# A change to a kernel

A Trainium2 kernel in Tile. Each change is traced through the code before it is run; then its result is given, and at the end why.

## The inputs

From the reference program:

~~~python
D_MODEL = 1024
BATCH = 1
SEQ = 256
DEPTH = 2
DEC_BATCH = 1
DEC_SEQ = 1024
PAST_LEN = 512
GRID_W = 64
MIX_W = D_MODEL
ATT_W = MIX_W // 2
SSM_W = MIX_W - ATT_W
N_HEADS = 4
D_V = ATT_W // N_HEADS
D_SUB = D_V // 2
ROPE_AXIS = D_SUB // 2
ROPE_THETA = 10000.0
Q_BLOCK = 128
SSM_CH = 16
SSM_GROUPS = SSM_W // SSM_CH
SSM_P = 64
D_FF = 2 * D_MODEL
CONV_W = 3
N_MOD = 6
EPS = 1e-6
kernel_name = 'hybrid_diffattn_s5_dit_step'
~~~

The reference program's inputs, by name, type and shape:

~~~text
x_prompt: float32 [1, 256, 1024]
x_sample: float32 [1, 1024, 1024]
cache_k: float32 [1, 2, 512, 4, 2, 64]
cache_v: float32 [1, 2, 512, 4, 128]
state_ssm: float32 [1, 2, 2, 32, 64, 2]
c: float32 [1, 1024]
c_ctx: float32 [1024]
w_mod: float32 [2, 1024, 6144]
b_mod: float32 [2, 6144]
g_norm1: float32 [2, 1024]
w_in: float32 [2, 1024, 2048]
q_norm: float32 [2, 64]
k_norm: float32 [2, 64]
lambda_q1: float32 [2, 64]
lambda_k1: float32 [2, 64]
lambda_q2: float32 [2, 64]
lambda_k2: float32 [2, 64]
subln_g: float32 [2, 128]
ssm_lambda_re: float32 [2, 2, 32, 64]
ssm_lambda_im: float32 [2, 2, 32, 64]
ssm_log_step: float32 [2, 2, 32]
ssm_b_re: float32 [2, 2, 32, 64, 16]
ssm_b_im: float32 [2, 2, 32, 64, 16]
ssm_c_re: float32 [2, 2, 32, 16, 64]
ssm_c_im: float32 [2, 2, 32, 16, 64]
ssm_d: float32 [2, 512]
w_glu: float32 [2, 512, 512]
b_glu: float32 [2, 512]
w_out: float32 [2, 1024, 1024]
g_norm2: float32 [2, 1024]
w_up: float32 [2, 1024, 4096]
conv_w: float32 [2, 3, 4096]
conv_b: float32 [2, 4096]
w_down: float32 [2, 2048, 1024]
~~~

## The kernel

This version passes the check below. Parts that the changes do not touch are left out, as marked.

~~~python
import contextlib
import itertools
import math
from contextlib import ExitStack
import concourse.bass as bass
import concourse.tile as tile
from concourse import mybir
from concourse._compat import with_exitstack
from concourse.masks import make_identity
F32 = mybir.dt.float32
F32R = mybir.dt.float32r
I32 = mybir.dt.int32
AF = mybir.ActivationFunctionType
ALU = mybir.AluOpType
AX = mybir.AxisListType
PSUM = bass.MemoryType.PSUM
DRAM = bass.MemoryType.DRAM
P = 128
D = 1024
KT = 8
NL = 1024
NC = 256
N = NL + NC
CH = ((0, 512, 0), (512, 512, 0), (1024, 256, 1))
GR = ((1, 2), (0,))
GC = ((512, N), (0, 512))
DEPTH = 2
H = 4
FF = 2048
EPS = 1e-6
# ... lines 31 to 37 stand in the diff
        dst = TAPS[name]
        nc.sync.dma_start(dst, ap.bitcast(F32) if ap.dtype == F32R else ap)
def dram(ap, off, pat):
    return bass.AP(tensor=ap.tensor, offset=ap.offset + off, ap=pat)
def f32(ap):
    return ap.bitcast(F32)
class with_bufs:
    def __init__(self, pool, **bufs):
        self.pool, self.bufs = pool, bufs
    def tile(self, shape, dt, tag, name, bufs=None):
        return self.pool.tile(shape, dt, tag=tag, bufs=bufs or self.bufs[tag], name=name)
class Carve:
    def __init__(self, get, size):
        self.get, self.size, self.cur, self.used, self.tags = get, size, None, 0, {}
    def tile(self, shape, dt, tag, bufs, name):
        n = math.prod(shape[1:])
        if tag not in self.tags:
            if self.cur is None or self.used + n > self.size:
                self.cur, self.used = self.get(), 0
            self.tags[tag] = self.cur[:, self.used:self.used + n]
            self.used += n
        ap = self.tags[tag] if dt == F32 else self.tags[tag].bitcast(dt)
        dims = "abcd"[:len(shape) - 1]
        if len(dims) == 1:
            return ap
        return ap.rearrange(f"p ({' '.join(dims)}) -> p {' '.join(dims)}", **dict(zip(dims, shape[1:])))
class Kern:
    def __init__(self, ctx, tc, a):
        self.tc, self.nc, self.a = tc, tc.nc, a
        self.ctx = ctx
        pool = lambda name, bufs, **kw: ctx.enter_context(tc.tile_pool(name=name, bufs=bufs, **kw))
        self.cst = pool("cst", 1)
        self.dp = pool("dp", 1, space=DRAM)
        self.psp, self.ptags, self.alias = None, {}, {}
        self.wp = pool("wp", 8)
        self.ap_ = pool("ap", 16)
        self.nm = 0
    def name(self, s):
        self.nm += 1
        return f"{s}_{self.nm}"
    def psum(self, alias=None, **tags):
        st = ExitStack()
        old = self.psp, self.ptags, self.alias
        self.psp = st.enter_context(self.tc.tile_pool(name=self.name("ps"), bufs=1, space=PSUM, reuse_waits="tile"))
        self.ptags, self.alias = tags, alias or {}
        def restore():
            self.psp, self.ptags, self.alias = old
        st.callback(restore)
        return st
    def bank(self, s="b"):
        tag = self.alias.get(s, s if s in self.ptags else "b")
        return self.psp.tile([P, 512], F32, tag=tag, bufs=self.ptags[tag], name=self.name(s))
    def A(self, s, dt=F32, pool=None, tag="A", cols=N):
        return (pool or self.ap_).tile([P, cols], dt, tag=tag, name=self.name(s))
    def raw(self, s="raw"):
        return self.wp.tile([P, 1024], F32, tag="raw", bufs=3, name=self.name(s))
    def split(self, src, eng_hi="act", eng_lo="pool", n=1024):
        nc = self.nc
        hi = self.wp.tile([P, 1024], F32R, tag="w", name=self.name("wh"))
        lo = self.wp.tile([P, 1024], F32R, tag="w", name=self.name("wl"))
        if eng_hi == "act":
            nc.scalar.copy(hi[:, :n], src[:, :n])
        else:
            nc.vector.tensor_copy(hi[:, :n], src[:, :n])
        if eng_lo == "pool":
            nc.gpsimd.tensor_tensor(lo[:, :n], src[:, :n], f32(hi)[:, :n], op=ALU.subtract)
        else:
            nc.vector.tensor_tensor(lo[:, :n], src[:, :n], f32(hi)[:, :n], op=ALU.subtract)
        return hi, lo
# ... lines 107 to 120 left out
    def sincos(self, pool, sn, cs, ang, n, tag):
# ... lines 122 to 128 left out
        v.tensor_scalar(k, k, MAGIC, None, op0=ALU.subtract)
# ... lines 130 to 137 left out
        v.scalar_tensor_tensor(sn, sn, 1.0, r, op0=ALU.add, op1=ALU.mult)
        v.tensor_scalar(cs, z, -1.0 / 3628800, None, op0=ALU.mult)
        for c in (1.0 / 40320, -1.0 / 720, 1.0 / 24, -0.5):
            v.scalar_tensor_tensor(cs, cs, c, z, op0=ALU.add, op1=ALU.mult)
        v.tensor_scalar(cs, cs, 1.0, None, op0=ALU.add)
        for _ in range(2):
# ... lines 144 to 162 stand in the diff
        make_identity(nc, self.ident)
        self.ones = cst.tile([P, 1], F32, name="ones")
        nc.vector.memset(self.ones, 1.0)
        self.zero = cst.tile([P, 1], F32, name="zero")
        nc.vector.memset(self.zero, 0.0)
        self.mhalf = cst.tile([P, 1], F32, name="mhalf")
        nc.vector.memset(self.mhalf, -0.5)
    def setup(self):
        nc, a, cst = self.nc, self.a, self.cst
        t = self.A("vab")
# ... lines 173 to 178 left out
        for nm, r0, n in (("g_norm1", 0, 8), ("g_norm2", 8, 8), ("b_mod", 16, 48), ("b_glu", 64, 4), ("conv_b", 68, 32)):
            nc.sync.dma_start(va[r0:r0 + n], row(a[nm]))
        nc.sync.dma_start(vb[0:96], a["conv_w"].rearrange("l w (r c) -> (w r) l c", c=P))
        nc.sync.dma_start(vb[96:97], row(a["subln_g"]))
        pb = self.bank()
        for l in range(DEPTH):
            nc.tensor.transpose(pb[:, l * P:(l + 1) * P], va[:, l], self.ident)
            nc.tensor.transpose(pb[:, (2 + l) * P:(3 + l) * P], vb[:, l], self.ident)
        V = cst.tile([P, 4, P], F32, name="V")
        nc.vector.tensor_copy(V, pb.rearrange("p (a b) -> p a b", a=4))
        self.VA, self.VB = [V[:, 0], V[:, 1]], [V[:, 2], V[:, 3]]
        tiles = lambda nm, n: [cst.tile([P, n, 2], F32, name=f"{nm}{l}") for l in range(DEPTH)]
        self.mod, self.A1, self.A2 = tiles("mod", 48), tiles("A1_", 8), tiles("A2_", 8)
# ... lines 192 to 196 left out
    def lambdas(self):
        nc, a, cst = self.nc, self.a, self.cst
# ... lines 199 to 207 left out
        self.nlam = cst.tile([P, 2], F32, name="nlam")
        self.subg = cst.tile([P, 2], F32, name="subg")
# ... lines 210 to 214 left out
    def mods(self, l, rounds):
        nc = self.nc
        for r in rounds:
            pb = self.bank("mod")
# ... lines 219 to 248 left out
        ss, sq = self.cst.tile([P, 10], F32, name="ss"), self.A("sq")
        xs, xp = a["x_sample"], a["x_prompt"]
# ... lines 251 to 272 left out
            t = self.wp.tile([P, 1024], F32, tag="raw", bufs=3, name=self.name("yn"))
# ... lines 274 to 287 left out
    def norm(self, pool, x, gr, A, B, hh, hl, tags=("T",), r=None):
        nc, v = self.nc, self.nc.vector
        c0, c1 = GC[gr]
# ... lines 291 to 304 left out
        rb = []
# ... lines 306 to 325 left out
    def column_sums(self, sq):
        ms, n = self.bank("ms"), sq.shape[1] // P
        for i in range(n):
            self.nc.tensor.matmul(ms[:, i:i + 1], sq[:, i * P:(i + 1) * P], self.ones, start=True, stop=True)
        return ms[:, 0:n]
# ... lines 331 to 334 left out
    def mm(self, wh, wl, wcol, kts, rh, rl, banks, gr=None, first=True, last=True):
        nc = self.nc
        for gr in (0, 1) if gr is None else (gr,):
            for n, (wk, k) in enumerate(kts):
                for p, (w, r) in enumerate(((wh, rh), (wh, rl), (wl, rh))):
                    for j in GR[gr]:
                        c0, cw, _ = CH[j]
                        nc.tensor.matmul(banks[j][:, 0:cw], w[:, wcol(wk):wcol(wk) + P], r[k][:, c0:c0 + cw],
                                         start=first and n == 0 and p == 0, stop=last and n == len(kts) - 1 and p == 2)
# ... lines 344 to 351 left out
        for _ in norm:
# ... lines 353 to 358 left out
    def wtile(self, w, col, kts=KT, row=0):
        t = self.raw()
        self.last_w = self.nc.sync.dma_start(t.rearrange("p (k c) -> p k c", k=kts),
                               w[row:row + kts * P, col:col + 1024 // kts].rearrange("(k p) c -> p k c", p=P))
        return t
# ... lines 364 to 456 left out
    def s5_setup(self, dst, tmp):
# ... lines 458 to 465 left out
        pb = self.bank("s5t")
        idm = self.ident[0:M, 0:M]
        st = ld[0:M, 256:512].rearrange("r (p e) -> r p e", e=2)
        for i, src in enumerate((ld[0:M, 0:128], ld[0:M, 128:256], st[:, :, 0], st[:, :, 1])):
# ... lines 470 to 473 left out
        for l, S in enumerate(dst):
# ... lines 475 to 530 left out
        for l, S in enumerate(dst):
# ... lines 532 to 553 left out
            Y, X = S["Y"], S["X"]
# ... lines 555 to 571 left out
        S, tiles = {}, []
# ... lines 573 to 583 left out
    def s5(self, pool, l, S, u_d, y_d, kt_d, new_ssm):
# ... lines 585 to 590 left out
        LE, LW, Bb, X, Y, mu, h0, h0s = (S[k] for k in ("LE", "LW", "Bb", "X", "Y", "mu", "h0", "h0s"))
# ... lines 592 to 684 left out
        def states(pr, E, WT, TP, U, tb, dec):
            Z, Q = t("Z", (2, 2, 160), 1), t("Q", (2, 2, 160), 1)
# ... lines 687 to 721 left out
            nc.scalar.copy(Hs[:, :, 1, 32], h0s[:, 1, gp])
            return Hs
        def outputs(pr, Hs, E, WT, TP, U, tb, dec):
            py = self.bank("y")
            for j in range(2):
                o = slice(j * 160, (j + 1) * 160)
# ... lines 728 to 731 left out
            nc.scalar.copy(ys, py[:, 0:320].rearrange("p (j c) -> p j c", j=2))
            for j in range(2):
                o = (2 * pr + j) * 16 * N
                nc.sync.dma_start(dram(y_d, o, [[128, 8], [N, 16], [1, 128]]), ys[:, j, 0:128])
                nc.sync.dma_start(dram(y_d, o + NL, [[32, 8], [N, 16], [1, 32]]), ys[:, j, 128:160])
        p = kernels(0, *prep(0))
        yield
        for pr in range(16):
            Hs = states(pr, *p)
            yield
            nxt = prep(pr + 1) if pr < 15 else None
            yield
            outputs(pr, Hs, *p)
            yield
            if nxt:
# ... lines 747 to 753 stand in the diff
            zm = self.A("z")
            nc.sync.dma_start(zm[:, 0:NL].rearrange("p (t c) -> p t c", t=8), dram(y_d, m * P * N + 896, [[N, P], [-128, 8], [1, 128]]))
            nc.sync.dma_start(zm[:, NL:N].rearrange("p (t c) -> p t c", t=8), dram(y_d, m * P * N + NL + 224, [[N, P], [-32, 8], [1, 32]]))
            nc.scalar.activation(zm, zm, AF.Gelu_apprx_tanh)
            h, lo = self.A("zh", F32R), self.A("zl", F32R)
            v.tensor_copy(h, zm)
            v.tensor_tensor(lo, zm, f32(h), op=ALU.subtract)
            z.append(zm)
            zh.append(h)
            zl.append(lo)
            yield
# ... lines 765 to 830 stand in the diff
                 "v": lambda h: a["cache_v"][0, l, :, h].rearrange("(i p) d -> p i d", p=P)}
        def load(src, n):
            t = pool.tile([P, 512], F32, tag="nat", bufs=3, name=self.name("nat"))
            nc.sync.dma_start(t[:, 0:n * P].rearrange("p (i c) -> p i c", c=P), src)
            return t
        def tr(t, n):
# ... lines 837 to 859 stand in the diff
            g.tensor_tensor(r2[0:64, o], x[64:128], f32(r2)[64:128, o], op=ALU.subtract)
        class Head:
# ... lines 862 to 868 stand in the diff
            s.VX = pool.tile([P, 512], F32, tag="vx", bufs=2, name=self.name("vx"))
            qt = lambda n: self.wp.tile([P, 1024], F32R, tag="w", name=self.name(n))
# ... lines 871 to 1012 stand in the diff
        nc, v = self.nc, self.nc.vector
        w = [self.VB[l][:, i * 32 + m:i * 32 + m + 1] for i in range(3)]
        for j, (c0, cw, s) in enumerate(CH):
            nc.scalar.activation(z[:, c0:c0 + cw], b[j][:, 0:cw], AF.Identity, bias=self.VA[l][:, 68 + m:69 + m], scale=w[1])
        def add(o0, n, bk, i0, wt):
            v.scalar_tensor_tensor(z[:, o0:o0 + n], b[bk][:, i0:i0 + n], wt, z[:, o0:o0 + n], op0=ALU.mult, op1=ALU.add)
# ... lines 1019 to 1030 left out
    def ffn(self, pool, l, x, hh, hl, norm, after):
        nc, v = self.nc, self.nc.vector
        def make(m):
            return self.split(self.wtile(self.a["w_up"][l], m * P)) + ({},)
        def use(m, st, gr):
            wh, wl, b = st
            b.update(self.banks("up", gr))
# ... lines 1038 to 1060 left out
        PR = dict(pool=pool, tag="PR")
        first = []
        ms = (16, 0, 17)
        self.staggered(3, lambda i: make(ms[i]), lambda i, st, gr: use(ms[i], st, gr) or (gr and first.append(st)), norm)
        prev = None
        for g in range(8):
# ... lines 1067 to 1076 left out
            if g < 7:
                prev = cur
        W = [[wdown(g, dq) for dq in range(2)] for g in (6, 7)]
        for gr in range(2):
# ... lines 1081 to 1093 left out
def tile_backbone(ctx: ExitStack, tc: tile.TileContext, a: dict, outs: list):
    nc = tc.nc
    y_prompt, y_sample, new_k, new_v, new_ssm = outs
    K = Kern(ctx, tc, a)
    SQ = [K.dp.tile([N, 512], F32, name=f"{s}_d{l}") for l in range(DEPTH) for s in "qkv"]
    region = lambda nm, **kw: tc.tile_pool(name=nm, bufs=1, reuse_waits="tile", **kw)
    x_d = [K.dp.tile([KT, P, N], F32, name=f"x_d{l}") for l in range(DEPTH)]
# ... lines 1101 to 1103 left out
    R = r3.enter_context(region("r3"))
    X = lambda: [R.tile([P, N], F32, tag="X", bufs=8, name=K.name("x")) for _ in range(KT)]
    x = X()
    RT = with_bufs(R, T=3, PR=4)
    ps = K.psum(b=8)
    K.constants()
    K.setup()
    ss = K.load_x(x)
    get = lambda pool: lambda n, nm: pool.tile([P, n], F32, tag=nm, bufs=1, name=K.name(nm))
    S0, _ = K.s5_views(get(R1P))
    S1, tiles1 = K.s5_views(lambda n, nm: K.A(nm))
    setup = K.s5_setup((S0, S1), Carve(lambda: K.A("s5w"), N))
    next(setup)
    for _ in K.mods(0, [0]):
        pass
    r = K.rms(ss, 10)
    next(setup, None)
    s5_d = K.dp.tile([P, sum(n for _, n in tiles1)], F32, name="s5_d")
# ... lines 1122 to 1125 left out
    K.lambdas()
    n1 = lambda gr, l, r=None: K.norm(RT, x, gr, K.A1[l], K.mod[l][:, 0:8, :], hh, hl, r=r)
    hh, hl = [], []
    for _ in n1(0, 0, r[:, 4:10]):
        pass
    for l in range(DEPTH):
# ... lines 1132 to 1138 stand in the diff
            for d in range(KT):
                nc.sync.dma_start(x_d[l][d], x[d])
        r3.close()
        if l:
            r1p = ExitStack()
            R1P = r1p.enter_context(region(f"r1p_{l}"))
            S0, tiles = K.s5_views(get(R1P))
            o = 0
            for t, n in tiles:
                nc.gpsimd.dma_start(t[:, 0:n], s5_d[:, o:o + n])
                o += n
        K.tabp = r1p.enter_context(region(f"r1q_{l}"))
        tables = K.rope_tables(K.tabp, l, "k", nc.gpsimd)
        ps.close()
        with region(f"r1_{l}") as R1, K.psum(b=3, si=2, y=1, kt=1, mod=1, alias=dict(ct="kt", wt="kt")):
            if True:
                weave(K.qkv(R1, l, hh, hl, tables, q_d, k_d, v_d, new_k, new_v), 30,
                      (K.s5(R1, l, S0, u_d, y_d, kt_d, new_ssm), 65, 26),
# ... lines 1157 to 1164 stand in the diff
        R = r3.enter_context(region(f"r3_{l}"))
        RT = with_bufs(R, T=3, PR=4)
        for _ in range(4):
            K.A("pr", pool=RT, tag="PR")
        X = lambda: [R.tile([P, N], F32, tag="X", bufs=8, name=K.name("x")) for _ in range(KT)]
# ... lines 1170 to 1187 stand in the diff
        hh, hl = [], []
        after = n1(0, l + 1) if l + 1 < DEPTH else K.store_x(x, y_prompt, y_sample, 0)
        K.ffn(RT, l, x, h2, l2, g1, after)
        for _ in after:
            pass
    for _ in K.store_x(x, y_prompt, y_sample, 1):
        pass
    ps.close()
    r3.close()
def weave(main, n, *others):
    done = [0] * len(others)
    for i in range(n):
        for j, (g, steps, over) in enumerate(others):
            while done[j] < min(steps, -(-(i + 1) * steps // over)):
                next(g, None)
                done[j] += 1
        next(main, None)
    for g in (main,) + tuple(o[0] for o in others):
        for _ in g:
            pass
def rope_constants():
    import numpy as np
    n = np.arange(NL)
    inv = (1.0 / (np.float32(10000.0) ** (np.arange(16, dtype=np.float32) / np.float32(16)))).astype(np.float32)
    out = np.zeros((NL, 2, 2, 2, 16), np.float32)
# ... lines 1213 to 1235 left out
~~~

## The check

Each version is built for the chip and then run in the instruction-level simulator with its race detector on. The run must end, and the outputs must be finite and agree with the reference within bounds. A version can fail by a data race, a semaphore race, a deadlock, NaN or inf, wrong values, a read of memory that it has not written, or a refusal by the build. The simulator fills memory that was never written with NaN and refuses most reads of bytes that still belong to an earlier tile. Tile gives a tile its slot at its first write; tiles of one tag take their slots in the order in which the code first writes them, while other ready work may be reordered; a deadlock over slots is found when the kernel is built.

## Change 1, to the kernel above

~~~diff
--- before.py
+++ after.py
@@ -31,7 +31,14 @@
 MAGIC = 12582912.0
 TAPS = None
 E0B = 5
-ATT_ORDER = (0, 1, 2, 3, 8, 9, 4, 5, 6, 7)
+FPOS = True
+LAG = 1
+BGS = ((0, 1, 4, 5, 8, 9, 12, 13), (0, 4, 8, 12), (0, 4, 8, 12), (0, 3, 4, 5, 7, 8, 10, 11, 12, 14), ())
+LATE = True
+PLAN = ({2: "c", 3: "c", 5: "c", 6: "p", 7: "p", 10: "p", 11: "p", 14: "p", 15: "p"},) + 2 * (
+    {1: "c", 2: "c", 3: "p", 5: "c", 6: "fp", 7: "p", 9: "f", 10: "p", 11: "p", 13: "f", 14: "p", 15: "f"},) + (
+    {1: "c", 2: "c", 5: "c", 6: "f", 9: "f", 13: "f", 15: "f"}, {0: "f", 1: "f"})
+CTX_AT, FIN_AT, RA, AVN, AVK, PIPE = 2, 2, 3, (1,1,1), 0, False
 TCKW = dict(schedule_with_timeline_sim=True)
 def tap(nc, name, ap):
     if TAPS is not None and name in TAPS:
@@ -144,19 +151,32 @@
             v.tensor_tensor(z, sn, sn, op=ALU.mult)
             v.scalar_tensor_tensor(sn, sn, 2.0, cs, op0=ALU.mult, op1=ALU.mult)
             v.tensor_scalar(cs, z, -2.0, 1.0, op0=ALU.mult, op1=ALU.add)
-    def rsqrt(self, pool, v, n, tag, eng="pool"):
+    def rsqrt(self, pool, v, n, tag, eng="dve"):
+        y = pool.tile([P, 10], F32, tag=f"{tag}y", bufs=2, name=self.name(tag))[:, 0:n]
+        for _ in self.rsqrt_steps(pool, y, v, n, tag, eng):
+            pass
+        return y
+    def rsqrt_steps(self, pool, y, v, n, tag, eng="dve"):
         nc = self.nc
-        t = lambda s: pool.tile([P, 10], F32, tag=f"{tag}{s}", bufs=2, name=self.name(tag))[:, 0:n]
-        y, w = t("y"), t("w")
-        if eng == "pool":
-            nc.gpsimd.tensor_tensor(y, v, self.mhalf[:, 0:1].to_broadcast([P, n]), op=ALU.pow)
+        w = pool.tile([P, 10], F32, tag=f"{tag}w", bufs=2, name=self.name(tag))[:, 0:n]
+        steps = 1
+        if eng == "dve":
+            i = pool.tile([P, 10], I32, tag=f"{tag}i", bufs=2, name=self.name(tag))[:, 0:n]
+            nc.vector.tensor_scalar(i, v.bitcast(I32), 1, None, op0=ALU.logical_shift_right)
+            yield
+            nc.vector.tensor_scalar(y.bitcast(I32), i, -1.0, 1597463007.0, op0=ALU.mult, op1=ALU.add)
+            yield
+            steps = 3
         else:
             nc.scalar.activation(w, v, AF.Sqrt)
             nc.vector.reciprocal(y, w)
-        nc.vector.tensor_tensor(w, y, y, op=ALU.mult)
-        nc.vector.scalar_tensor_tensor(w, w, -0.5, v, op0=ALU.mult, op1=ALU.mult)
-        nc.vector.scalar_tensor_tensor(y, w, 1.5, y, op0=ALU.add, op1=ALU.mult)
-        return y
+        for _ in range(steps):
+            nc.vector.tensor_tensor(w, y, y, op=ALU.mult)
+            yield
+            nc.vector.scalar_tensor_tensor(w, w, -0.5, v, op0=ALU.mult, op1=ALU.mult)
+            yield
+            nc.vector.scalar_tensor_tensor(y, w, 1.5, y, op0=ALU.add, op1=ALU.mult)
+            yield
     def constants(self):
         nc, cst = self.nc, self.cst
         self.ident = cst.tile([P, P], F32, name="ident")
@@ -747,7 +767,7 @@
                 p = kernels(pr + 1, *nxt)
             yield
         nc.sync.dma_start(dram(new_ssm, l * 8192, [[2, 128], [256, 32], [1, 2]]), FS)
-    def glu(self, pool, l, y_d, o_d):
+    def glu(self, pool, l, y_d, o_d, out):
         nc, v = self.nc, self.nc.vector
         z, zh, zl = [], [], []
         for m in range(4):
@@ -765,66 +785,78 @@
         for m2 in range(2):
             wh, wl = self.split(self.wtile(self.a["w_glu"][l], m2 * 256, kts=4))
             for m in (2 * m2, 2 * m2 + 1):
-                big = self.psp.tile([P, 1024], F32, tag="S2", bufs=2, name=self.name("glu"))
-                b = [big[:, 0:512], big[:, 512:1024], self.bank("glu")]
+                b = [self.bank("glu") for _ in CH]
                 self.mm(wh, wl, lambda k: k * 256 + (m % 2) * P, [(k, k) for k in range(4)], zh, zl, b)
                 for j, (c0, cw, s) in enumerate(CH):
                     sg = pool.tile([P, 512], F32, tag="at", bufs=3, name=self.name("sg"))
                     nc.scalar.activation(sg[:, 0:cw], b[j][:, 0:cw], AF.Sigmoid, bias=self.VA[l][:, 64 + m:65 + m])
                     v.tensor_tensor(z[m][:, c0:c0 + cw], sg[:, 0:cw], z[m][:, c0:c0 + cw], op=ALU.mult)
-                nc.sync.dma_start(o_d[m], z[m])
-                yield
-    def exps(self, pool, banks, e0):
+                nc.sync.dma_start(o_d[:, m // 2, m % 2], z[m][:, 0:512])
+                yield
+        S = [self.A("o", F32R) for _ in range(5)]
+        for m in range(4):
+            h1, l1, h2, l2 = S[m][:, 0:512], S[m][:, 512:1024], S[m][:, 1024:1280], S[4][:, m * 256:(m + 1) * 256]
+            for h, lo, c in ((h1, l1, slice(512, 1024)), (h2, l2, slice(1024, N))):
+                nc.scalar.copy(h, z[m][:, c])
+                v.tensor_tensor(lo, z[m][:, c], f32(h), op=ALU.subtract)
+            out.append({1: (h1, l1), 2: (h2, l2)})
+            yield
+    def w_ssm(self, l, x_d, o_d, og):
         nc, v = self.nc, self.nc.vector
-        s = lambda tag, n: pool.tile([P, n], F32, tag=tag, bufs=4, name=self.name(tag))
-        e1 = pool.tile([P, 1536], F32, tag="e1", bufs=2, name=self.name("e1"))
-        rs = s("rs", 2)
-        for i, (bs, e) in enumerate(zip(banks, (e0, e1))):
-            two = len(bs) > 1
-            bs = list(enumerate(bs))[::-1]
-            mx, ac = s("mx", 3), s("ac", 2) if two else rs[:, i:i + 1]
-            for j, (b, c0, w) in bs:
-                v.tensor_reduce(mx[:, j:j + 1], b, axis=AX.X, op=ALU.max, negate=True)
-            if two:
-                v.tensor_tensor(mx[:, 2:3], mx[:, 0:1], mx[:, 1:2], op=ALU.min)
-            for j, (b, c0, w) in bs:
-                nc.scalar.activation(e[:, c0:c0 + w], b, AF.Exp, bias=mx[:, 2:3] if two else mx[:, 0:1], accum_out=ac[:, j:j + 1])
-            if two:
-                v.tensor_tensor(rs[:, i:i + 1], ac[:, 0:1], ac[:, 1:2], op=ALU.add)
-        return e1, rs
-    def combine(self, pool, l, e0, e1, rs, nk, r0):
-        nc, v = self.nc, self.nc.vector
-        cf = pool.tile([P, 2], F32, tag="cf", bufs=4, name=self.name("cf"))
-        v.reciprocal(cf[:, 0:1], rs[:, 1:2])
-        v.scalar_tensor_tensor(cf[:, 1:2], rs[:, 0:1], self.nlam[:, l:l + 1], cf[:, 0:1], op0=ALU.mult, op1=ALU.mult)
-        for c0 in range(0, nk, 512):
-            c = slice(c0, min(c0 + 512, nk))
-            v.scalar_tensor_tensor(e0[:, c], e1[:, c], cf[:, 1:2], e0[:, c], op0=ALU.mult, op1=ALU.add)
-        nc.gpsimd.tensor_copy(r0, rs[:, 0:1])
-    def av(self, pool, es, vs, out):
-        nc = self.nc
-        po = self.bank("av")
-        nkt = len(vs)
-        def turn(kp):
-            pb = self.bank("aT")
-            for k2 in range(2):
-                for qi in range(2):
-                    k = 2 * kp + k2
-                    o = k2 * 256 + qi * P
-                    nc.tensor.transpose(pb[:, o:o + P], es[qi][:, k * P:(k + 1) * P], self.ident)
-            at = pool.tile([P, 512], F32, tag="at", bufs=3, name=self.name("at"))
-            nc.scalar.copy(at, pb)
-            return at
-        nxt = turn(0)
-        for kp in range(nkt // 2):
-            at, nxt = nxt, turn(kp + 1) if kp + 1 < nkt // 2 else None
-            for k2 in range(2):
-                k = 2 * kp + k2
-                nc.tensor.matmul(po[:, 0:256], vs[k], at[:, k2 * 256:(k2 + 1) * 256], start=k == 0, stop=k == nkt - 1)
-            if kp == nkt // 4 - 1:
-                yield
-        nc.scalar.copy(out, po[:, 0:256])
-    def attention(self, pool, l, q_d, k_d, v_d, oh, ol, glu):
+        ds = [(gr, d) for gr in range(2) for d in range(KT)]
+        def load_w(d):
+            w = self.raw("ws")
+            nc.sync.dma_start(w[:, 0:512].rearrange("p (k c) -> p k c", k=4),
+                              self.a["w_out"][l, 512:D, d * P:(d + 1) * P].rearrange("(k p) c -> p k c", p=P))
+            return w
+        def load_x(gr, d):
+            x = self.raw("xs")[:, 0:GC[gr][1] - GC[gr][0]]
+            nc.sync.dma_start(x, x_d[d][:, GC[gr][0]:GC[gr][1]])
+            return x
+        def split(w):
+            hl = self.wp.tile([P, 1024], F32R, tag="raw", bufs=3, name=self.name("wo"))
+            v.tensor_copy(hl[:, 0:512], w[:, 0:512])
+            v.tensor_tensor(hl[:, 512:1024], w[:, 0:512], f32(hl)[:, 0:512], op=ALU.subtract)
+            return hl
+        w = load_w(0)
+        yield
+        hl = split(w)
+        for n, (gr, d) in enumerate(ds):
+            if n + 1 < len(ds):
+                w = load_w(ds[n + 1][1])
+            x = load_x(gr, d)
+            if gr and not d:
+                og, ts = [], []
+                yield
+                for _ in range(2):
+                    ts.append(self.wp.tile([P, 1024], F32, tag="w", name=self.name("os")))
+                    nc.sync.dma_start(ts[-1].rearrange("p (m c) -> p m c", m=2), o_d[:, len(ts) - 1])
+                yield
+                for t in ts:
+                    yield
+                    for m in range(2):
+                        S, src = self.A("o", F32R), t[:, m * 512:(m + 1) * 512]
+                        nc.scalar.copy(S[:, 0:512], src)
+                        nc.gpsimd.tensor_tensor(S[:, 512:1024], src, f32(S)[:, 0:512], op=ALU.subtract)
+                        og.append({0: (S[:, 0:512], S[:, 512:1024])})
+                    yield
+            for j in GR[gr]:
+                yield
+                o, cw, s = CH[j]
+                b = self.bank("bg")
+                for k in range(4):
+                    h, lo = og[k][j]
+                    for p, (a, r) in enumerate(((0, h), (0, lo), (512, h))):
+                        nc.tensor.matmul(b[:, 0:cw], hl[:, a + k * P:a + (k + 1) * P], r, start=k == 0 and p == 0, stop=k == 3 and p == 2)
+                yield
+                xs = x[:, o - GC[gr][0]:o - GC[gr][0] + cw]
+                v.scalar_tensor_tensor(xs, b[:, 0:cw], self.mod[l][:, 16 + d, s:s + 1], xs, op0=ALU.mult, op1=ALU.add)
+                if j == GR[gr][-1]:
+                    self.last_x = nc.sync.dma_start(x_d[d][:, GC[gr][0]:GC[gr][1]], x)
+                    if n + 1 < len(ds):
+                        hl = split(w)
+        yield
+    def attention(self, pool, l, q_d, k_d, v_d, oh, ol, glu, bg, rest):
         nc, a, v, g = self.nc, self.a, self.nc.vector, self.nc.gpsimd
         rows = lambda src, h, i0, n: src[i0 * P:(i0 + n) * P, h * P:(h + 1) * P].rearrange("(i p) c -> p i c", p=P)
         cache = {"k": lambda h: a["cache_k"][0, l, :, h].rearrange("(i p) s d -> p i (s d)", p=P),
@@ -837,23 +869,25 @@
             pb = self.bank("qkT")
             for i in range(n):
                 nc.tensor.transpose(pb[:, i * P:(i + 1) * P], t[:, i * P:(i + 1) * P], self.ident)
+            return pb, n
+        def sb(pb, n):
             x = pool.tile([P, 512], F32, tag="natT", bufs=2, name=self.name("natT"))
             nc.scalar.copy(x[:, 0:n * P], pb[:, 0:n * P])
             return x
-        def put_k(x, K, c0):
+        def put_k(x, K, c0, g=g, cp=g.tensor_copy):
             a0, a1 = K
             o = slice(c0, c0 + x.shape[1])
-            g.tensor_copy(a0[0:64, o], x[0:64])
-            g.tensor_copy(a1[64:128, o], x[64:128])
+            cp(a0[0:64, o], x[0:64])
+            cp(a1[64:128, o], x[64:128])
             g.tensor_tensor(a0[64:128, o], x[0:64], f32(a0)[0:64, o], op=ALU.subtract)
             g.tensor_tensor(a1[0:64, o], x[64:128], f32(a1)[64:128, o], op=ALU.subtract)
-        def put_q(x, Q, c0):
+        def put_q(x, Q, c0, g=g, cp=g.tensor_copy):
             o = slice(c0, c0 + x.shape[1])
             (q1, q2), (r1, r2) = Q
-            g.tensor_copy(q1[0:64, o], x[0:64])
-            g.tensor_copy(q2[64:128, o], x[0:64])
-            g.tensor_copy(r1[0:64, o], x[64:128])
-            g.tensor_copy(r2[64:128, o], x[64:128])
+            cp(q1[0:64, o], x[0:64])
+            cp(q2[64:128, o], x[0:64])
+            cp(r1[0:64, o], x[64:128])
+            cp(r2[64:128, o], x[64:128])
             g.tensor_tensor(q1[64:128, o], x[0:64], f32(q1)[0:64, o], op=ALU.subtract)
             g.tensor_tensor(q2[0:64, o], x[0:64], f32(q1)[0:64, o], op=ALU.subtract)
             g.tensor_tensor(r1[64:128, o], x[64:128], f32(r2)[64:128, o], op=ALU.subtract)
@@ -862,7 +896,9 @@
             pass
         def prep(h):
             s = Head()
+            put = lambda f, *a: f(*a, cp=v.tensor_copy) if h == 0 else f(*a)
             s.r0s = pool.tile([P, 10], F32, tag="r0s", bufs=2, name=self.name("r0s"))
+            s.ms = self.cst.tile([P, 10], F32, tag="oms", bufs=2, name=self.name("oms"))
             s.K = [self.A("k0", F32R), self.A("k1", F32R)]
             s.KX = [pool.tile([P, 512], F32R, tag="kx", bufs=4, name=self.name("kx")) for _ in range(2)]
             s.V = self.A("v")
@@ -871,142 +907,293 @@
             qc = lambda n: pool.tile([P, 256], F32R, tag="qc", bufs=4, name=self.name(n))
             s.Q = [(qt("q1"), qt("q2")), (qt("r1"), qt("r2"))]
             s.QC = [(qc("q1"), qc("q2")), (qc("r1"), qc("r2"))]
-            s.orw = None
+            s.orw = s.oh = None
             bk = lambda t, n: [t[:, k * P:(k + 1) * P] for k in range(n)]
-            s.lat = [[(s.K, 0, 512)], [(s.K, 512, 512)], [(s.K, 1024, 256), (s.KX, 0, 256)]], bk(s.V, 10) + bk(s.VX, 2), 1536
-            s.ctx = [[(s.KX, 256, 256)]], bk(s.VX, 4)[2:], 256
+            s.keys = [(s.K, 0, 512)], [(s.K, 512, 512)], [(s.K, 1024, 256), (s.KX, 0, 256)]
+            s.vl, s.vc = bk(s.V, 10) + bk(s.VX, 2), bk(s.VX, 4)[2:]
             tc_, tq = load(cache["k"](h), 4), load(rows(q_d, h, 0, 4), 4)
             yield s
-            put_k(tr(tc_, 4), s.K, 0)
-            yield
+            pb = tr(tc_, 4)
+            yield
+            put(put_k, sb(*pb), s.K, 0)
             tk = load(rows(k_d, h, 0, 4), 4)
-            put_q(tr(tq, 4), s.Q, 0)
+            yield
+            pb = tr(tq, 4)
+            yield
+            put(put_q, sb(*pb), s.Q, 0)
+            t2 = load(rows(k_d, h, 4, 4), 4)
             blk = lambda t, i, n: t[:, i * P:(i + n) * P].rearrange("p (i c) -> p i c", c=P)
             nc.sync.dma_start(blk(s.V, 0, 4), cache["v"](h))
             nc.sync.dma_start(blk(s.V, 4, 6), rows(v_d, h, 0, 6))
             nc.sync.dma_start(blk(s.VX, 0, 4), rows(v_d, h, 6, 4))
             yield
-            t2 = load(rows(k_d, h, 4, 4), 4)
-            put_k(tr(tk, 4), s.K, 512)
-            yield
+            pb = tr(tk, 4)
+            yield
+            put(put_k, sb(*pb), s.K, 512)
             t3 = load(rows(q_d, h, 4, 4), 4)
-            x = tr(t2, 4)
-            put_k(x[:, 0:256], s.K, 1024)
-            put_k(x[:, 256:512], s.KX, 0)
-            yield
+            yield
+            pb = tr(t2, 4)
+            yield
+            x = sb(*pb)
+            put(put_k, x[:, 0:256], s.K, 1024)
+            put(put_k, x[:, 256:512], s.KX, 0)
             t4 = load(rows(k_d, h, 8, 2), 2)
-            t5 = load(rows(q_d, h, 8, 2), 2)
-            put_k(tr(t4, 2)[:, 0:256], s.KX, 256)
-            yield
-            put_q(tr(t3, 4), s.Q, 512)
-            yield
-            put_q(tr(t5, 2)[:, 0:256], s.QC, 0)
-            yield
-        def scores(s, i):
-            keys = (s.lat if i < 8 else s.ctx)[0]
-            sl = slice((i % 8) * P, (i % 8) * P + P)
-            banks = []
-            for sub, q in enumerate(s.Q if i < 8 else s.QC):
-                S2 = self.psp.tile([P, 1024], F32, tag="S2", bufs=2, name=self.name("S2"))
-                S1 = self.bank("S1") if len(keys) > 2 else None
+            nc.sync.dma_start(t4[:, 256:512].rearrange("p (i c) -> p i c", c=P), rows(q_d, h, 8, 2))
+            yield
+            pb = tr(t3, 4)
+            yield
+            put(put_q, sb(*pb), s.Q, 512)
+            yield
+            pb = tr(t4, 4)
+            yield
+            x = sb(*pb)
+            put(put_k, x[:, 0:256], s.KX, 256)
+            put(put_q, x[:, 256:512], s.QC, 0)
+            yield
+        def scores(t, sub):
+            sl, q = slice(t.i * P, (t.i + 1) * P), t.s.Q[sub]
+            out = []
+            for j, pieces in enumerate(t.s.keys):
+                b = self.bank("S")
                 for p in range(2):
-                    for j, pieces in reversed(list(enumerate(keys))):
-                        b, o = (S2, j * 512) if j < 2 else (S1, 0)
-                        for n, (kk, c0, w) in enumerate(pieces):
-                            nc.tensor.matmul(b[:, o:o + w], q[p][:, sl], kk[sub][:, c0:c0 + w], start=p == 0 and n == 0,
-                                             stop=p == 1 and n == len(pieces) - 1)
-                            o += w
-                banks.append([(S2, 0, 1024), (S1, 1024, 512)] if S1 is not None else [(S2[:, 0:256], 0, 256)])
-            return banks
-        def finish(s):
-            orw, sq = s.orw, self.A("osq")
-            nc.scalar.activation(sq, orw, AF.Square)
-            ex = pool.tile([P, 10], F32, tag="ex", bufs=2, name=self.name("ex"))
-            v.scalar_tensor_tensor(ex, s.r0s, EPS, s.r0s, op0=ALU.mult, op1=ALU.mult)
-            ms = self.column_sums(sq)
-            m = pool.tile([P, 10], F32, tag="msv", bufs=2, name=self.name("msv"))
-            v.scalar_tensor_tensor(m, ms, 1.0 / P, ex, op0=ALU.mult, op1=ALU.add)
-            r = self.rsqrt(self.cst, m, 10, "ra")
-            yield
-            for j, (c0, cw, _) in enumerate(CH):
+                    o = 0
+                    for n, (kk, c0, w) in enumerate(pieces):
+                        nc.tensor.matmul(b[:, o:o + w], q[p][:, sl], kk[sub][:, c0:c0 + w], start=p == 0 and n == 0,
+                                         stop=p == 1 and n == len(pieces) - 1)
+                        o += w
+                out.append((b, j * 512, 512))
+            return out
+        small = lambda tag, n: pool.tile([P, n], F32, tag=tag, bufs=6, name=self.name(tag))
+        class Tile:
+            def __init__(t, h, i):
+                t.i, t.s = (i + 4) % 8 if h == H - 1 else i, heads[h]
+                t.e = [pool.tile([P, 1536], F32, tag=f"e{j}", bufs=b, name=self.name(f"e{j}")) for j, b in ((0, E0B), (1, 2))]
+                t.rs = t.s.r0s[:, i:i + 1], small("rs", 1)
+                t.ac = [None, None]
+        def maxima(bs):
+            mx = small("mx", 4)
+            for j, (b, c0, w) in enumerate(bs):
+                v.tensor_reduce(mx[:, j:j + 1], b, axis=AX.X, op=ALU.max, negate=True)
+                yield
+            if len(bs) == 1:
+                return mx[:, 0:1]
+            v.tensor_reduce(mx[:, 3:4], mx[:, 0:len(bs)], axis=AX.X, op=ALU.min)
+            return mx[:, 3:4]
+        def exps(t, sub, bs, mx):
+            many = len(bs) > 1
+            t.ac[sub] = small("ac", 3) if many else t.rs[sub]
+            for j, (b, c0, w) in enumerate(bs):
+                nc.scalar.activation(t.e[sub][:, c0:c0 + w], b, AF.Exp, bias=mx, accum_out=t.ac[sub][:, j:j + 1])
+                yield
+        def total(t, sub):
+            if t.ac[sub] is not t.rs[sub]:
+                v.tensor_reduce(t.rs[sub], t.ac[sub], axis=AX.X, op=ALU.add)
+        def combine(e0, e1, rs, t=None):
+            if t:
+                total(t, 1)
+                yield
+            cf = pool.tile([P, 2], F32, tag="cf", bufs=4, name=self.name("cf"))
+            v.reciprocal(cf[:, 0:1], rs[1])
+            yield
+            if PIPE:
+                yield
+            v.scalar_tensor_tensor(cf[:, 1:2], rs[0], self.nlam[:, l:l + 1], cf[:, 0:1], op0=ALU.mult, op1=ALU.mult)
+            yield
+            n = e0.shape[1]
+            for c0 in range(0, n, 512):
+                c = slice(c0, min(c0 + 512, n))
+                v.scalar_tensor_tensor(e0[:, c], e1[:, c], cf[:, 1:2], e0[:, c], op0=ALU.mult, op1=ALU.add)
+                yield
+        def av(s, es, vs, o):
+            nkt = len(vs)
+            def turn(kp):
+                pb = self.bank("aT")
+                for k2 in range(2):
+                    for qi in range(2):
+                        k = 2 * kp + k2
+                        c = k2 * 256 + qi * P
+                        nc.tensor.transpose(pb[:, c:c + P], es[qi][:, k * P:(k + 1) * P], self.ident)
+                at = pool.tile([P, 512], F32, tag="at", bufs=3, name=self.name("at"))
+                nc.scalar.copy(at, pb)
+                return at
+            nxt = turn(0)
+            yield
+            po = self.bank("av")
+            for kp in range(nkt // 2):
+                at, nxt = nxt, turn(kp + 1) if kp + 1 < nkt // 2 else None
+                for k2 in range(2):
+                    k = 2 * kp + k2
+                    nc.tensor.matmul(po[:, 0:256], vs[k], at[:, k2 * 256:(k2 + 1) * 256], start=k == 0, stop=k == nkt - 1)
+                if nxt is None:
+                    if s.orw is None:
+                        s.orw = self.A("orw")
+                    nc.scalar.copy(s.orw[:, o:o + 256], po[:, 0:256])
+                    sq = pool.tile([P, 256], F32, tag="osq", bufs=1, name=self.name("osq"))
+                    nc.scalar.activation(sq, po[:, 0:256], AF.Square)
+                yield nxt is None
+            ex = pool.tile([P, 2], F32, tag="ex", bufs=2, name=self.name("ex"))
+            r0 = s.r0s[:, o // P:o // P + 2]
+            v.scalar_tensor_tensor(ex, r0, EPS, r0, op0=ALU.mult, op1=ALU.mult)
+            for i in range(2):
+                nc.tensor.matmul(po[:, 256 + i:257 + i], sq[:, i * P:(i + 1) * P], self.ones, start=True, stop=True)
+            v.scalar_tensor_tensor(s.ms[:, o // P:o // P + 2], po[:, 256:258], 1.0 / P, ex, op0=ALU.mult, op1=ALU.add)
+        def context(s):
+            ec = pool.tile([P, 1536], F32, tag="e1", bufs=2, name=self.name("ec"))
+            es = []
+            for i in (8, 9):
+                sl, e = slice((i - 8) * P, (i - 7) * P), ec[:, (i - 8) * 512:(i - 7) * 512]
+                b = self.bank("ctx")
+                for sub, q in enumerate(s.QC):
+                    for p in range(2):
+                        nc.tensor.matmul(b[:, sub * 256:(sub + 1) * 256], q[p][:, sl], s.KX[sub][:, 256:512], start=p == 0, stop=p == 1)
+                yield
+                mx, rs = small("mx", 4), (s.r0s[:, i:i + 1], small("rs", 1))
+                v.tensor_reduce(mx[:, 0:2], b.rearrange("p (s k) -> p s k", s=2), axis=AX.X, op=ALU.max, negate=True)
+                for sub in range(2):
+                    c = slice(sub * 256, (sub + 1) * 256)
+                    nc.scalar.activation(e[:, c], b[:, c], AF.Exp, bias=mx[:, sub:sub + 1], accum_out=rs[sub])
+                yield
+                es.append((e, rs))
+            yield
+            for e, rs in es:
+                for _ in combine(e[:, 0:256], e[:, 256:512], rs):
+                    pass
+            avs.append(av(s, [e for e, _ in es], s.vc, NL))
+            yield
+        def finish(s, chunks):
+            i0, i1 = min(CH[j][0] for j in chunks) // P, max(CH[j][0] + CH[j][1] for j in chunks) // P
+            r = self.cst.tile([P, 10], F32, tag="ray", bufs=2, name=self.name("ra"))
+            steps = self.rsqrt_steps(self.cst, r[:, i0:i1], s.ms[:, i0:i1], i1 - i0, "ra")
+            trickle.append(steps)
+            yield
+            yield
+            while trickle:
+                drip()
+            for j in chunks:
+                c0, cw, _ = CH[j]
                 b = self.bank("rb")
                 for i in range(c0 // P, (c0 + cw) // P):
                     nc.tensor.transpose(b[:, i * P - c0:(i + 1) * P - c0], r[:, i:i + 1].to_broadcast([P, P]), self.ident)
-                v.scalar_tensor_tensor(orw[:, c0:c0 + cw], orw[:, c0:c0 + cw], self.subg[:, l:l + 1], b[:, 0:cw],
-                                       op0=ALU.mult, op1=ALU.mult)
-                yield
-            h, lo = self.A("oah", F32R), self.A("oal", F32R)
-            nc.scalar.copy(h, orw)
-            g.tensor_tensor(lo, orw, f32(h), op=ALU.subtract)
-            oh.append(h)
-            ol.append(lo)
-            yield
-        order = ATT_ORDER
-        tiles = [(h, i) for h in range(H) for i in order]
-        heads = {}
+                yield
+                c = slice(c0, c0 + cw)
+                v.scalar_tensor_tensor(s.orw[:, c], s.orw[:, c], self.subg[:, l:l + 1], b[:, 0:cw], op0=ALU.mult, op1=ALU.mult)
+                if j != chunks[-1]:
+                    yield
+            if s.oh is None:
+                s.oh, s.ol = self.A("oah", F32R), self.A("oal", F32R)
+                oh.append(s.oh)
+                ol.append(s.ol)
+            c = slice(i0 * P, i1 * P)
+            nc.scalar.copy(s.oh[:, c], s.orw[:, c])
+            g.tensor_tensor(s.ol[:, c], s.orw[:, c], f32(s.oh)[:, c], op=ALU.subtract)
+            yield
+        heads, avs, late, trickle = {}, [], [], []
         def start(h):
             g = prep(h)
             heads[h] = next(g)
             return g
-        first = start(0)
+        def both(g):
+            for _ in g:
+                if next(g, 0) == 0:
+                    return
+                yield
+        first = both(start(0))
         for _ in itertools.zip_longest(glu, first):
             pass
-        nk = lambda s, i: (s.lat if i < 8 else s.ctx)[2]
-        def expo(n):
-            h, i = tiles[n]
-            e0 = pool.tile([P, 1536], F32, tag="e0", bufs=E0B, name=self.name("e0"))
-            return (e0,) + self.exps(pool, banks.pop(n), e0)
-        banks = {0: scores(heads[0], order[0])}
-        cur = None
-        es, nxt, fin, avs = [], None, None, None
-        for n in range(len(tiles) + 1):
-            if n < len(tiles):
-                h, i = tiles[n]
-                if i == order[1] and h + 1 < H:
-                    nxt = start(h + 1)
-                if n + 1 < len(tiles):
-                    h2, i2 = tiles[n + 1]
-                    banks[n + 1] = scores(heads[h2], i2)
-                new = expo(n)
-            if avs is not None:
-                next(avs, None)
-            if cur is not None:
-                hp, ip = tiles[n - 1]
-                s = heads[hp]
-                self.combine(pool, l, *cur, nk(s, ip), s.r0s[:, ip:ip + 1])
-                es.append(cur[0])
-                for gen in (nxt, fin):
-                    if gen is not None:
-                        next(gen, None)
-                if len(es) == 2:
-                    if avs is not None:
-                        for _ in avs:
-                            pass
-                    if s.orw is None:
-                        s.orw = self.A("orw")
-                    avs = self.av(pool, es, (s.lat if ip < 8 else s.ctx)[1], s.orw[:, (ip // 2) * 256:(ip // 2 + 1) * 256])
-                    es = []
-                if ip == order[1] and hp > 0:
-                    fin = finish(heads[hp - 1])
-            cur = new
-            yield
-        for _ in avs:
-            pass
-        for _ in finish(heads[H - 1]):
-            pass
+        def turn_av(n=1):
+            for _ in range(n):
+                if late and late[0][1] >= LAG:
+                    next(late.pop()[0], None)
+                if late:
+                    late[0][1] += 1
+                if avs and next(avs[0], 0) == 1:
+                    late.append([avs.pop(0), 0])
+        step = lambda g: next(g or iter(()), None)
+        def drip():
+            if trickle and next(trickle[0], 0) == 0:
+                trickle.pop()
+        order = self.tc.manual_schedule(engines={mybir.EngineType.PE, mybir.EngineType.DVE, mybir.EngineType.Activation})
+        with order:
+            tiles = [(h, i) for h in range(H) for i in range(8)]
+            nxt = fin = ctx = None
+            step(bg)
+            step(bg)
+            done, pair = None, []
+            t = None
+            for n, (h, i) in enumerate(tiles + [(H, 0)]):
+                prev, t = t, Tile(h, i) if h < H else None
+                if i == 1:
+                    nxt = start(h + 1) if h + 1 < H else None
+                if i == 0:
+                    ctx = context(heads[h]) if h < H else None
+                if i == 3 and 0 < h < H:
+                    fin = finish(heads[h - 1], (0, 1, 2))
+                if h == H:
+                    step(fin)
+                    fin = finish(heads[H - 1], (1, 2))
+                for sub in range(2):
+                    if t:
+                        bs = scores(t, sub)
+                    plan = PLAN[h].get(2 * i + sub, "")
+                    gens = [{"p": nxt, "c": ctx, "f": fin}[x] for x in plan]
+                    if 2 * i + sub in BGS[h]:
+                        gens.append(bg)
+                    after = [gen for gen in gens if (LATE if gen is bg else FPOS)]
+                    for gen in gens:
+                        if gen not in after:
+                            step(gen)
+                    turn_av(AVN[0])
+                    for gen in after:
+                        step(gen)
+                    small_ops = combine(*prev.e, prev.rs, prev) if sub == 0 and prev else None
+                    if t:
+                        m = maxima(bs)
+                        while True:
+                            try:
+                                next(m)
+                            except StopIteration as x:
+                                mx = x.value
+                                break
+                            drip()
+                        for k, _ in enumerate(exps(t, sub, bs, mx)):
+                            if k == AVK:
+                                turn_av(AVN[1 + sub])
+                        if len(bs) <= AVK:
+                            turn_av(AVN[1 + sub])
+                    if small_ops:
+                        for _ in small_ops:
+                            drip()
+                        pair.append(prev.e[0])
+                        if len(pair) == 2:
+                            avs.append(av(prev.s, pair, prev.s.vl, (prev.i // 2) * 256))
+                            pair = []
+                    elif t:
+                        total(t, 0)
+                    for gen in gens:
+                        step(gen)
+            for gen in (fin, bg):
+                for _ in gen:
+                    pass
+            while avs or late:
+                turn_av()
+        rest.append(finish(heads[H - 1], (0,)))
+        yield
     def accumulate(self, l, x, banks, gt, d):
         for j, b in banks.items():
             c0, cw, s = CH[j]
             self.nc.vector.scalar_tensor_tensor(x[d][:, c0:c0 + cw], b[:, 0:cw], self.mod[l][:, gt + d, s:s + 1],
                                                 x[d][:, c0:c0 + cw], op0=ALU.mult, op1=ALU.add)
-    def w_out(self, l, x, oh, ol, norm):
+    def w_out(self, l, x, oh, ol, norm, rest):
         for gr in range(2):
             for d in range(KT):
-                wh, wl = self.split(self.wtile(self.a["w_out"][l], d * P))
+                if d % 2 == 0:
+                    with self.tc.issue_after(self.last_x.ins):
+                        w = self.wtile(self.a["w_out"][l], d * P, kts=4)
+                    wh, wl = self.split(w)
                 b = self.banks("wo", gr)
-                order = [(k, k) for k in (0, 1, 2, 4, 5, 6, 7, 3)]
-                self.mm(wh, wl, lambda k: k * P, order, oh, ol, b, gr)
+                self.mm(wh, wl, lambda k: k * 256 + d % 2 * P, [(k, k) for k in range(4)], oh, ol, b, gr)
                 self.accumulate(l, x, b, 16, d)
+                next(iter(()) if gr else rest, None)
                 if gr and d in (1, 3, 5):
                     next(norm)
     def conv(self, l, z, b, m):
@@ -1132,7 +1319,7 @@
         u_d = K.dp.tile([512, N], F32, name=f"u_d{l}")
         y_d = K.dp.tile([512, N], F32, name=f"y_d{l}")
         kt_d = K.dp.tile([32, 16, 240], F32, name=f"kt_d{l}")
-        o_d = K.dp.tile([4, P, N], F32, name=f"o_d{l}")
+        o_d = K.dp.tile([P, 2, 2, 512], F32, name=f"o_d{l}")
         q_d, k_d, v_d = SQ[3 * l:3 * l + 3]
         K.u_proj(RT, l, hh, hl, u_d, n1(1, l, None if l else r[:, 0:4]))
         with tc.issue_after(K.last_w.ins) if l == 0 else contextlib.nullcontext():
@@ -1157,8 +1344,9 @@
                       (itertools.chain(K.mods(0, [1, 2]), K.mods(1, [0, 1, 2])) if l == 0 else iter(()), 40, 30))
         r1p.close()
         oh, ol = [], []
-        with region(f"r2_{l}") as R2, K.psum(aT=3, av=1, alias=dict(qkT="aT", ms="aT", rb="aT", S1="aT", glu="aT")):
-            for _ in K.attention(R2, l, q_d, k_d, v_d, oh, ol, K.glu(R2, l, y_d, o_d)):
+        with region(f"r2_{l}") as R2, K.psum(S=5, aT=2, av=1, alias=dict(qkT="aT", ms="aT", rb="aT", glu="S", ctx="aT", bg="aT")):
+            og, rest = [], []
+            for _ in K.attention(R2, l, q_d, k_d, v_d, oh, ol, K.glu(R2, l, y_d, o_d, og), K.w_ssm(l, x_d[l], o_d, og), rest):
                 pass
         ps = K.psum(b=8)
         r3 = ExitStack()
@@ -1170,18 +1358,10 @@
         x = X()
         for d in range(KT):
             nc.sync.dma_start(x[d], x_d[l][d])
-        for m in range(4):
-            h_, l_ = K.A("osh", F32R), K.A("osl", F32R)
-            o = K.A("os", pool=RT, tag="T")
-            nc.sync.dma_start(o, o_d[m])
-            nc.scalar.copy(h_, o)
-            nc.vector.tensor_tensor(l_, o, f32(h_), op=ALU.subtract)
-            oh.append(h_)
-            ol.append(l_)
         hh, hl = [], []
         n2 = lambda gr: K.norm(RT, x, gr, K.A2[l], K.mod[l][:, 24:32, :], hh, hl, ("PR", "PR", "PR", "PR", "T", "T"))
         g0 = n2(0)
-        K.w_out(l, x, oh, ol, g0)
+        K.w_out(l, x, oh, ol, g0, rest[0])
         for _ in g0:
             pass
         g1, h2, l2 = n2(1), hh, hl
~~~

### Trace

1. Diff, in order.
- Constants: `ATT_ORDER` goes; `BGS`, `PLAN`, `LAG = 1`, `AVN = (1,1,1)`, `AVK = 0` come in.
- `rsqrt`: the Pool power is replaced by a shift and magic constant on the Vector engine, with three Newton steps. Scratch tags `y`, `w`, `i`.
- `glu`: banks from tag `S`; `o_d` becomes [P, 2, 2, 512]; five `A` tiles `S` hold split chunks 1 and 2.
- `w_ssm`: new, adds half of the output projection to `x_d` in DRAM, banks `bg` (tag `aT`).
- `attention`: `prep` in smaller steps, `Tile`, `maxima`, `exps`, `combine`, `av`, `context`, `finish` in pieces, and a manual order for PE, DVE and Activation.
- `w_out`: four k-tiles, two column blocks per weight load, steps of `rest`.
- Caller: PSUM S=5, aT=2, av=1; the `o_d` reload of four tiles goes.

2. `rsqrt_steps`. Does the arithmetic hold? `i` is the input's bits shifted right by 1; then `-1.0 * i + 1597463007.0` is computed in fp32, since the Trainium skill's VectorE page says integer operands are converted and exact only below 2^24. The low bits round off, leaving a rough seed, and three Newton steps repair it. The shift is the first writer of `i`, the integer write fills `y`, and `w` is written before it is read. Closed.

3. PSUM. 5+2+1 is 8 banks. Can the two `aT` slots be exhausted under the fixed order? In an ordinary slot with `p`: `turn_av`, then `tr` writes one `aT` bank, the first of the exps runs, `turn_av` writes a second bank whose copy follows at once, and the second step of `p` copies out the first. In h=1, slot 6 with `fp`, the first two steps of `finish` take no bank. In h=0, slot 5 with `c` and `bg`, `context` is at its bank-free fifth step. No third unread bank appears.

4. Bank `av`, one slot. The old `po` is read last by the `s.ms` write of the late part. With `LAG = 1`, the turn after the pop runs only `turn(0)` of the next `av`; the following turn runs `late.pop()` first and then that next `av`'s first matmul. The old reader precedes the new writer. Closed.

5. `A` slots, 16. `bg` steps: 2 before the loop, 16 in h=0, 8 in h=1, 8 in h=2. The generator has 1 yield, then 4 per `d`, so the last gr=0 matmul is step 33, in h=2 slot 12. Until then live: S 5, head 2 three, head 3 three, `oh`/`ol` of head 0 two, `orw` of heads 1 and 2: 15. `oh`/`ol` of head 1 are first written at step 8 of `finish`, slot 15, after the S tiles are free. That fits.

6. `o_d`. Writer: `nc.sync.dma_start(o_d[:, m // 2, m % 2], z[m][:, 0:512])`. Reader: `o_d[:, len(ts) - 1]` into [P, 2, 512], where `len(ts)-1` runs 0, 1. All four blocks are written in `glu`, which is drained before the loop. Closed.

7. `Tile` and the last head's new order. The lines:
`t.i, t.s = (i + 4) % 8 if h == H - 1 else i, heads[h]` and `t.rs = t.s.r0s[:, i:i + 1], small("rs", 1)`.
The query block is `t.i`, but the sum's column is the plain `i`. For heads 0 to 2 the two agree. For head 3, trip i=0 handles block 4 and puts its sum in column 0; i=1: block 5, column 1; i=4: block 0, column 4; i=7: block 3, column 7.

8. Who reads these columns by block? `avs.append(av(prev.s, pair, prev.s.vl, (prev.i // 2) * 256))` passes `prev.i`, which is `t.i`. For head 3's first pair, `prev.i` is 5, so o = 512, and the end of `av` takes `r0 = s.r0s[:, o // P:o // P + 2]`, columns 4 and 5. `ex` is then computed on DVE from them.

9. Are columns 4 and 5 written by then? The pair is appended at the end of i=2, sub 0. Each sub makes two turns. An `av` over 12 key tiles yields once after `turn(0)` and six times in its loop, the last with True. An earlier `av` might still be queued, which would only delay this one, so the count is taken from the queue: pairs come every two trips (four subs, eight turns) and an `av` takes seven turns, with the context's `av` (1 key pair, two turns) also inserted. Taking an empty queue: i=2 sub 1 two turns, i=3 four, i=4 sub 0 the seventh and then the lag turn, i=4 sub 1 the `ex` at `AVN[0]`. Column 4 comes from `total(t, 0)` at the end of i=4 sub 1, column 5 at i=5 sub 1.

10. Does the queue delay rescue it? Head 2's last pair is appended at i=0 sub 0 of head 3 and context's `av` in slot 5 (i=2 sub 1), behind head 3's first pair. Seven turns for head 2's last pair start at i=0 sub 1: two there, four in i=1, the seventh at i=2 sub 0, before the first pair is appended. The queue is empty at the append unless head 2 left older work; its pairs, eight turns apart with seven used, leave at most the context's two turns of slack to recover. A backlog of one turn or two would move `ex` within i=4 sub 1 or i=5 sub 0, still before column 5's total at i=5 sub 1.

11. Does something else fill those bytes? `context` writes only columns 8 and 9; columns 0 to 3 come from i=0..3. `r0s` has two buffers, so head 3 takes head 1's slot, whose columns 4 and 5 hold head 1's sums. DVE is in the manual order, so the read stays ahead of the totals. The tile is head 3's, the bytes are not: a read of another tile's data, which the simulator refuses.

12. `finish` for the remaining chunk uses `cst` and `ap_` tiles only, and `bank("rb")` falls to tag `b`; this holds.

13. Forecast: most new paths close. The column index of `r0s` for head 3 is certain on every schedule, since DVE order is fixed, and its first effect is a read of bytes that the tile has not written. Values would change only slightly, through EPS, so a refusal of the read is the expected first failure.

Verdict before the run: it reads memory that it has not written, or goes out of bounds (chance of passing: 6 in 100).

### Result

The version read memory that it had not written, or went out of bounds.

~~~text
RuntimeError: Attempt to read data for sbuf tensor r0s_1631_7413 (id: 1219) accessed memory that's potentially conflicting with
  - r0s_1161_5568 (line 900, id: 932)
~~~

## Trying a fix

Steps 7 to 9 found this fault: `r0s_1631` is the last head's sums tile, `r0s_1161`, allocated at line 900, the earlier owner of its slot. Step 8's `ex` reads columns 4 and 5 too early. Indexing by `t.i` aligns writers with readers; `context` already uses true block numbers.

~~~diff
--- before.py
+++ after.py
@@ -969,5 +969,5 @@
                 t.i, t.s = (i + 4) % 8 if h == H - 1 else i, heads[h]
                 t.e = [pool.tile([P, 1536], F32, tag=f"e{j}", bufs=b, name=self.name(f"e{j}")) for j, b in ((0, E0B), (1, 2))]
-                t.rs = t.s.r0s[:, i:i + 1], small("rs", 1)
+                t.rs = t.s.r0s[:, t.i:t.i + 1], small("rs", 1)
                 t.ac = [None, None]
         def maxima(bs):
~~~

For the last head, blocks 4 and 5 now fill columns 4 and 5 before their `combine` and thus before their `av` reads them; the later pairs follow the same rule. Heads 0 to 2 keep their columns. No tile, bank or instruction is added, so slot counts stay. The remaining risk is a fault after the stopped read, in the last `finish` or in `w_out`; both pieces of `finish` appear to cover the right columns. Chance of passing: 88 in 100.

The patched version passed the check.

The passing run bears out the index fault, and the last `finish` and `w_out` now get through the check; the patched version was not run on a chip. The patch cures the fault: the writer's column becomes the block that `ex` asks for, with no order added and no overlap or part of the change given up. The printed code shows no other place to mend, since `context` writes and reads columns 8 and 9 by block.

## Why change 1 failed

The deciding rule is in the check's text: the simulator refuses most reads of bytes that still belong to an earlier tile. Before the change, `combine` filled `s.r0s[:, ip:ip + 1]` by the block number, and `finish` read the tile only after all ten blocks of the head.

By the code, a chip would be harmed too: `ex` would use head 1's sums, and blocks 0 to 3 would later use the sums of blocks 4 to 7. Only the EPS term is wrong; whether that exceeds the bounds is not run.

The trace in hindsight. Step 7 decided it, by setting `t.i` against the plain `i` in `t.rs`. Steps 8 to 11 carried it to the read.

Recounted: seven turns plus the lag put `ex` at the ninth turn, the first of i=4, sub 1. The context's `av` joins at slot 5, behind the first pair. In step 5, `w_ssm` reaches step 33 in h=2, slot 12, and `finish` makes its `oh` at its eighth step.

The first run settles the refused read and stopped there. The patched version's pass covers what that run left open, the output projection and what follows attention included.

To carry over. When a change permutes the blocks that a loop handles, check that every per-block column is written and read by the same index. Where they differ, the read takes another block's value; count the turns to see whether it even comes before that column's first write, where it meets an earlier tile's bytes.
